# A change to a kernel

A Trainium2 kernel in Tile. Each change is traced through the code before it is run; then its result is given, and at the end why.

## The inputs

From the reference program:

~~~python
D_MODEL = 1024
BATCH = 1
SEQ = 512
DEPTH = 1
HEAD_DIM = 64
MIX_WIDTH = D_MODEL
NSA_HEADS = MIX_WIDTH // 2 // HEAD_DIM
NSA_KV_HEADS = 2
SWA_HEADS = MIX_WIDTH // 2 // HEAD_DIM
SWA_KV_HEADS = 2
CMP_BLOCK = 32
CMP_STRIDE = 16
CMP_HIDDEN = 256
SEL_BLOCK = 64
SEL_TOPK = 16
SEL_Q_CHUNK = 64
NSA_WINDOW = 512
SWA_WINDOW = 128
BAND_BLOCK = 128
N_NSA_BRANCHES = 3
D_FF = 2816
NORM_EPS = 1e-6
NEG_INF = -1e30
FORCE_SCORE = 1e9
ATTN_SCALE = HEAD_DIM ** -0.5
PROJ_SPLITS = (NSA_HEADS * HEAD_DIM, 2 * N_NSA_BRANCHES * NSA_KV_HEADS * HEAD_DIM, N_NSA_BRANCHES * NSA_HEADS, SWA_HEADS * HEAD_DIM, 2 * SWA_KV_HEADS * HEAD_DIM)
PROJ_WIDTH = sum(PROJ_SPLITS)
kernel_name = "hybrid_nsa_swa_sink_macaron_alibi"
_drawn_inputs = setup_inputs
def setup_inputs(seed: int = 0) -> dict:
    key = jax.random.key(seed)
    ks = jax.random.split(key, 24)
    L = DEPTH
    def nrm(k, shape, fan_in):
        return jax.random.normal(k, shape, jnp.float32) * fan_in ** -0.5
    def gain(k, shape):
        return 1.0 + 0.1 * jax.random.normal(k, shape, jnp.float32)
    return {
        'x': jax.random.normal(ks[0], (BATCH, SEQ, D_MODEL), jnp.float32),
        'ffn1_norm': gain(ks[1], (L, D_MODEL)),
        'ffn1_w_in': nrm(ks[2], (L, D_MODEL, 2 * D_FF), D_MODEL),
        'ffn1_w_out': nrm(ks[3], (L, D_FF, D_MODEL), D_FF),
        'mix_norm': gain(ks[4], (L, D_MODEL)),
        'w_mix_in': nrm(ks[5], (L, D_MODEL, PROJ_WIDTH), D_MODEL),
        'cmp_k_pos': 0.5 * jax.random.normal(ks[6], (L, CMP_BLOCK, HEAD_DIM), jnp.float32),
        'cmp_k_w1': nrm(ks[7], (L, CMP_BLOCK * HEAD_DIM, CMP_HIDDEN), CMP_BLOCK * HEAD_DIM),
        'cmp_k_b1': 0.02 * jax.random.normal(ks[8], (L, CMP_HIDDEN), jnp.float32),
        'cmp_k_w2': nrm(ks[9], (L, CMP_HIDDEN, HEAD_DIM), CMP_HIDDEN),
        'cmp_v_pos': 0.5 * jax.random.normal(ks[10], (L, CMP_BLOCK, HEAD_DIM), jnp.float32),
        'cmp_v_w1': nrm(ks[11], (L, CMP_BLOCK * HEAD_DIM, CMP_HIDDEN), CMP_BLOCK * HEAD_DIM),
        'cmp_v_b1': 0.02 * jax.random.normal(ks[12], (L, CMP_HIDDEN), jnp.float32),
        'cmp_v_w2': nrm(ks[13], (L, CMP_HIDDEN, HEAD_DIM), CMP_HIDDEN),
        'swa_sinks': 0.5 * jax.random.normal(ks[14], (L, SWA_HEADS), jnp.float32),
        'w_mix_out': nrm(ks[15], (L, MIX_WIDTH, D_MODEL), MIX_WIDTH),
        'ffn2_norm': gain(ks[16], (L, D_MODEL)),
        'ffn2_w_in': nrm(ks[17], (L, D_MODEL, 2 * D_FF), D_MODEL),
        'ffn2_w_out': nrm(ks[18], (L, D_FF, D_MODEL), D_FF),
        'final_norm': gain(ks[19], (D_MODEL,)),
    }
def setup_inputs(seed=0):
    import zlib
    import numpy as np
    out = dict(_drawn_inputs(seed))
    spreads = {}
    factors = {'cmp_k_pos': 5.06, 'cmp_k_b1': 8.0, 'cmp_v_b1': 8.0, 'swa_sinks': 4.455}
    for name, (base, spread) in spreads.items():
        noise = np.random.default_rng([zlib.crc32(name.encode()), seed]).standard_normal(out[name].shape)
        drawn = base * np.exp(spread * noise) if base else spread * noise
        out[name] = jnp.asarray(drawn.astype(out[name].dtype))
    for name, factor in factors.items():
        out[name] = (out[name] * factor).astype(out[name].dtype)
    return out
~~~

## The kernel

This version passes the check below.

~~~python
from contextlib import ExitStack
import numpy as np
import concourse.bass as bass
import concourse.tile as tile
from concourse import mybir
from concourse._compat import with_exitstack
F32 = mybir.dt.float32
F32R = mybir.dt.float32r
BF16 = mybir.dt.bfloat16
AF = mybir.ActivationFunctionType
ALU = mybir.AluOpType
AX = mybir.AxisListType
P = 128
T = 512
D = 1024
KB = D // P
DFF = 2816
FB = DFF // P
HD = 64
NCMP = 31
EPS = 1e-6
NEG = -1e33
ORD = ((0, 1, 2, 3), (0, 1, 2, 3))
NTMP, NRAW, NU = 10, 4, 27
ACT_R = (2,)
USE_POOL = ()
SH = (2.0, 0.5, 0.5, 0.5, 0.5, 0.5, 0.5, 0.5, 0.5)
C_ID, C_DIST, C_CMP, C_SWA, C_ROW, C_W = 0, 128, 640, 768, 896, 897
S_G1, S_GM, S_G2, S_GF, S_SINK, S_POS, S_B1, S_W = 0, 8, 16, 24, 32, 40, 72, 76
@with_exitstack
def tile_hybrid(ctx, tc, xT, f1_wi, f1_wo, wm_t, wm_n, cw1, cw2, small, wm_oa, wm_ob, wm_oc, f2_wi, f2_wo, const, out):
    nc = tc.nc
    V, A, G, PE = nc.vector, nc.scalar, nc.gpsimd, nc.tensor
    POOLS = {k: (G if k in USE_POOL else V) for k in ("sq", "wv", "wp", "wo", "win", "ql", "ol", "y")}
    sb = ctx.enter_context(tc.tile_pool(name="sb", bufs=1))
    psp = ctx.enter_context(tc.tile_pool(name="psp", bufs=1, space=bass.MemoryType.PSUM))
    NB = {"mm": 2, "sc": 3, "pt": 2, "pv": 1}
    def f(ap):
        return ap.bitcast(F32)
    def ps(tag="mm"):
        return psp.tile([P, 512], F32, tag=tag, name=tag, bufs=NB[tag])
    wide_ps = ["mm", "sc", "mm", "sc", "sc"]
    turn = [0]
    def ps_any():
        turn[0] += 1
        return ps(wide_ps[turn[0] % 5])
    def wide(dt=F32R):
        return sb.tile([P, 1056], dt, tag="u", name="u", bufs=NU)
    def unit(dt=F32R):
        return wide(dt)[:, :1024].rearrange("p (a t) -> p a t", a=2)
    def unit2():
        return sb.tile([P, 2, 512], F32R, tag="u2", name="u2", bufs=3)
    def tmp():
        return sb.tile([P, 512], F32, tag="tmp", name="tmp", bufs=NTMP)
    h = sb.tile([P, KB, 512], F32, tag="h", name="h")
    sm = sb.tile([P, S_W], F32, tag="sm", name="sm")
    nc.sync.dma_start(h[:, 0:1, :], xT[:, 0:1, :])
    nc.sync.dma_start(sm, small)
    ones = sb.tile([P, P], F32, tag="ones", name="ones")
    V.memset(ones, 1.0)
    epsc = sb.tile([P, 1], F32, tag="epsc", name="epsc")
    V.memset(epsc, EPS)
    A.copy(epsc, epsc)
    ident = sb.tile([P, P], F32, tag="ident", name="ident")
    rowm = sb.tile([P, 1], F32, tag="rowm", name="rowm")
    stream = []
    loaded, split = [], []
    AHEAD = NRAW
    def load_next(step=None):
        if stream:
            src, n, low = stream.pop(0)
            raw = sb.tile([P, 1024], F32, tag="raw", name="raw", bufs=AHEAD)
            for c0 in range(0, n, step or n):
                c = slice(c0, c0 + (step or n))
                nc.sync.dma_start(raw[:, c], src[:, c])
            loaded.append((raw, n, low))
    def split_next(step=None):
        if not loaded:
            load_next()
        if loaded:
            raw, n, low = loaded.pop(0)
            if low is None:
                split.append(raw)
                load_next()
                return
            wh = sb.tile([P, 1024], F32R, tag="wh", name="wh", bufs=2)
            wl = sb.tile([P, 1024], F32R, tag="wl", name="wl", bufs=2)
            for c0 in range(0, n, step or n):
                c = slice(c0, c0 + (step or n))
                A.copy(wh[:, c], raw[:, c])
                low.tensor_tensor(wl[:, c], raw[:, c], f(wh[:, c]), op=ALU.subtract)
            split.append((wh, wl))
            load_next()
    def next_w():
        while len(loaded) < AHEAD and stream:
            load_next()
        if not split:
            split_next()
        w = split.pop(0)
        split_next()
        return w
    for j in range(FB):
        stream += [(f1_wi[j, s], 1024, V) for s in range(2)]
    out_cols = [(0, 8), (8, 8), (16, 6)]
    for i in range(KB):
        stream += [(f1_wo[i, :, c * P : (c + n) * P], n * P, V) for c, n in out_cols]
    stream.append((wm_t[8], 1024, V))
    for b in range(4):
        stream.append((wm_n[b], 816, POOLS["wv"] if b % 2 else V))
    for b in (11, 12):
        stream.append((wm_t[b], 1024, V))
    VG = [V, POOLS["wp"]]
    for b in (9, 10, 0, 2):
        stream.append((wm_t[b], 1024, VG[b % 2]))
    stream += [(cw1[0, q], 1024, None) for q in range(4)]
    for b in (1, 3):
        stream.append((wm_t[b], 1024, VG[b // 2]))
    stream += [(cw1[1, q], 1024, None) for q in range(4)]
    for b in (4, 5, 6, 7):
        stream.append((wm_t[b], 1024, POOLS["wp"]))
    stream += [(wm_oa[c], 1024, POOLS["wo"]) for c in range(4)]
    stream += [(wm_ob[c], 1024, POOLS["wo"]) for c in range(2)]
    stream += [(wm_oc[c], 1024, V) for c in range(2)]
    for j in range(FB):
        stream += [(f2_wi[j, s], 1024, V) for s in range(2)]
    for i in range(KB):
        stream += [(f2_wo[i, :, c * P : (c + n) * P], n * P, V) for c, n in out_cols] * (2 if i == KB - 1 else 1)
    def parts(k, gcol, xs):
        gc = sm[:, gcol + k : gcol + k + 1]
        u = unit()
        xs.append(u)
        A.activation(u[:, 0, :], h[:, k, :], AF.Copy, scale=gc)
        V.scalar_tensor_tensor(u[:, 1, :], h[:, k, :], gc, f(u[:, 0, :]), op0=ALU.mult, op1=ALU.subtract)
    def squares(k, acc):
        if k == 0:
            A.activation(acc, h[:, k, :], AF.Square)
        else:
            sq = tmp()
            A.activation(sq, h[:, k, :], AF.Square)
            POOLS["sq"].tensor_tensor(acc, acc, sq, op=ALU.add)
    def feed(k, gcol, xs, acc):
        parts(k, gcol, xs)
        squares(k, acc)
    def new_acc():
        return sb.tile([P, 512], F32, tag="acc", name="acc", bufs=1)
    def rstd_bc(acc):
        s = ps("sc")
        PE.matmul(s, ones, acc, start=True, stop=True)
        rt = tmp()
        A.activation(rt, s, AF.Sqrt, scale=1.0 / D, bias=epsc[:, 0:1])
        bc = sb.tile([P, 512], F32, tag="bc", name="bc", bufs=1)
        V.reciprocal(bc, rt)
        return bc
    def mm3_steps(o, wh, wl, ks, xs, first, last):
        for q, k in ks:
            c = slice(q * P, (q + 1) * P)
            s0 = first and k == ks[0][1]
            s1 = last and k == ks[-1][1]
            PE.matmul(o, wh[:, c], xs[k][:, 0, :], start=s0, stop=False)
            PE.matmul(o, wh[:, c], xs[k][:, 1, :], start=False, stop=False)
            PE.matmul(o, wl[:, c], xs[k][:, 0, :], start=False, stop=s1)
            yield 0.65
    def run(gen):
        for _ in gen:
            pass
    def mm3(*a):
        run(mm3_steps(*a))
    state = {"squares": []}
    ALLK = [(k, k) for k in range(KB)]
    def ffn(xs, acc, gnext, want_x):
        bc = None
        gs, held = [], []
        def gated(pg, pu):
            z = tmp()
            V.tensor_tensor(z, pg, bc, op=ALU.mult)
            sg = tmp()
            A.activation(sg, z, AF.Silu)
            zu = tmp()
            V.tensor_tensor(zu, pu, bc, op=ALU.mult)
            gg = tmp()
            V.tensor_tensor(gg, zu, sg, op=ALU.mult)
            u = unit2() if len(gs) < 3 else unit()
            gs.append(u)
            A.copy(u[:, 0, :], gg)
            V.tensor_tensor(u[:, 1, :], gg, f(u[:, 0, :]), op=ALU.subtract)
        for j in range(FB):
            pz = []
            if state["squares"] and j == 0:
                two = [(split.pop(0), ps_any()) for _ in range(2)]
                pz = [o for _, o in two]
                steps = [mm3_steps(o, wh, wl, ALLK, xs, True, True) for (wh, wl), o in two]
                for _ in ALLK:
                    for g in steps:
                        next(g, None)
                for g in steps:
                    run(g)
                split_next()
                for _ in range(4):
                    squares(*state["squares"].pop(0))
            for s in range(2 - len(pz)):
                wh, wl = next_w()
                o = ps_any()
                mm3(o, wh, wl, ALLK, xs, True, True)
                pz.append(o)
                if bc is None:
                    todo = state["squares"]
                    for _ in range(4):
                        if todo:
                            squares(*todo.pop(0))
                    if not todo:
                        bc = rstd_bc(acc)
                        while held:
                            gated(*held.pop(0))
            if bc is None:
                held.append(pz)
            else:
                gated(*pz)
        if not want_x:
            return last_out(gs)
        nxs = []
        nacc = new_acc()
        for i in range(KB):
            o = ps_any()
            for c0, n in out_cols:
                wh, wl = next_w()
                mm3(o, wh, wl, [(q, c0 + q) for q in range(n)], gs, c0 == 0, c0 + n == FB)
            V.scalar_tensor_tensor(h[:, i, :], o, 0.5, h[:, i, :], op0=ALU.mult, op1=ALU.add)
            feed(i, gnext, nxs, nacc)
        return nxs, nacc
    def last_out(gs):
        sacc = new_acc()
        for i in range(KB - 1):
            o = ps_any()
            for c0, n in out_cols:
                wh, wl = next_w()
                mm3(o, wh, wl, [(q, c0 + q) for q in range(n)], gs, c0 == 0, c0 + n == FB)
            V.scalar_tensor_tensor(h[:, i, :], o, 0.5, h[:, i, :], op0=ALU.mult, op1=ALU.add)
            squares(i, sacc)
            A.activation(h[:, i, :], h[:, i, :], AF.Copy, scale=sm[:, S_GF + i : S_GF + i + 1])
        i = KB - 1
        gc = sm[:, S_GF + i : S_GF + i + 1]
        pend = None
        for t0 in (0, 256):
            ts = slice(t0, t0 + 256)
            o = ps_any()[:, :256]
            step = 0
            for c0, n in out_cols:
                wh, wl = next_w()
                for _ in mm3_steps(
                    o, wh, wl, [(q, c0 + q) for q in range(n)], [u[:, :, ts] for u in gs], c0 == 0, c0 + n == FB
                ):
                    step += 1
                    if pend is not None and step in (4, 9):
                        next(pend, None)
            V.scalar_tensor_tensor(h[:, i, ts], o, 0.5, h[:, i, ts], op0=ALU.mult, op1=ALU.add)
            sq = tmp()[:, :256]
            A.activation(sq, h[:, i, ts], AF.Square)
            pend = last_norm(t0, sacc, sq)
            V.tensor_scalar(h[:, i, ts], h[:, i, ts], gc, None, op0=ALU.mult)
        run(pend)
    def last_norm(t0, sacc, sq):
        ts = slice(t0, t0 + 256)
        pc = ps_any()
        for n in range(2):
            PE.matmul(pc[:, n : n + 1], sacc[:, t0 + n * P : t0 + (n + 1) * P], ones[:, 0:1], start=True, stop=False)
            PE.matmul(pc[:, n : n + 1], sq[:, n * P : (n + 1) * P], ones[:, 0:1], start=False, stop=True)
        rc = sb.tile([P, 2], F32, tag="rcl", name="rcl", bufs=2)
        A.activation(rc, pc[:, 0:2], AF.Sqrt, scale=1.0 / D, bias=epsc[:, 0:1])
        V.reciprocal(rc, rc)
        yield
        pb = ps_any()[:, :256]
        for n in range(2):
            PE.matmul(
                pb[:, n * P : (n + 1) * P], rc[:, n : n + 1].to_broadcast([P, P]), ident, start=True, stop=True
            )
        for k0 in range(0, KB, 2):
            y = tmp().rearrange("p (b t) -> p b t", b=2)
            for k in range(k0, k0 + 2):
                V.tensor_tensor(y[:, k - k0, :], h[:, k, ts], pb, op=ALU.mult)
            nc.sync.dma_start(out[:, k0 : k0 + 2, ts], y)
    acc = new_acc()
    xs = []
    first = []
    for _ in range(2):
        src, n, _e = stream.pop(0)
        raw = sb.tile([P, 1024], F32, tag="raw", name="raw", bufs=AHEAD)
        wh = sb.tile([P, 1024], F32R, tag="wh", name="wh", bufs=2)
        wl = sb.tile([P, 1024], F32R, tag="wl", name="wl", bufs=2)
        first.append((src, raw, wh, wl))
        split.append((wh, wl))
    def x_in(k, n):
        nc.sync.dma_start(h[:, k : k + n, :], xT[:, k : k + n, :])
    def w_in(j, c):
        nc.sync.dma_start(first[j][1][:, c], first[j][0][:, c])
    def w_parts(j, c):
        _s, raw, wh, wl = first[j]
        A.copy(wh[:, c], raw[:, c])
        V.tensor_tensor(wl[:, c], raw[:, c], f(wh[:, c]), op=ALU.subtract)
    ca, cb = slice(0, 512), slice(512, 1024)
    w_in(0, ca)
    x_in(1, 1)
    w_in(1, ca)
    x_in(2, 2)
    w_in(0, cb)
    w_in(1, cb)
    x_in(4, 2)
    x_in(6, 2)
    parts(0, S_G1, xs)
    w_parts(0, ca)
    parts(1, S_G1, xs)
    w_parts(1, ca)
    parts(2, S_G1, xs)
    parts(3, S_G1, xs)
    w_parts(0, cb)
    w_parts(1, cb)
    for k in range(4, KB):
        parts(k, S_G1, xs)
    state["squares"] = [(k, acc) for k in range(KB)]
    xs, acc = ffn(xs, acc, S_GM, True)
    cst = wide(F32)[:, :C_W]
    nc.sync.dma_start(cst, const)
    V.tensor_copy(ident, cst[:, C_ID : C_ID + P])
    V.tensor_copy(rowm, cst[:, C_ROW : C_ROW + 1])
    idb = sb.tile([P, P], BF16, tag="idb", name="idb")
    V.tensor_copy(idb, ident)
    swm = sb.tile([P, P], BF16, tag="swm", name="swm")
    V.tensor_copy(swm, cst[:, C_SWA : C_SWA + P])
    dist = sb.tile([P, 512], F32R, tag="dist", name="dist")
    V.tensor_copy(dist, cst[:, C_DIST : C_DIST + 512])
    diag = sb.tile([P, P], BF16, tag="diag", name="diag")
    V.tensor_copy(diag, cst[:, C_DIST + 384 : C_DIST + 512])
    dch = sb.tile([P, P], BF16, tag="dch", name="dch")
    V.tensor_copy(dch, cst[:, C_CMP : C_CMP + P])
    dcl = sb.tile([P, P], BF16, tag="dcl", name="dcl")
    V.tensor_tensor(dcl, cst[:, C_CMP : C_CMP + P], dch, op=ALU.subtract)
    def slopes(g):
        if state["slopes"][0] == g:
            return state["slopes"][1]
        a = sb.tile([P, 4, P], F32R, tag="sid", name="sid", bufs=1)
        b = sb.tile([P, 4, P], BF16, tag="sidb", name="sidb", bufs=1)
        for r in range(4):
            V.tensor_scalar(a[:, r, :], ident, 2.0 ** -(g * 4 + r + 1), None, op0=ALU.mult)
            V.tensor_scalar(b[:, r, :], ident, 2.0 ** -(g * 4 + r + 1), None, op0=ALU.mult)
        state["slopes"] = g, (a, b)
        return a, b
    state["slopes"] = None, None
    slopes(1)
    nsink = sb.tile([P, 8], F32, tag="nsink", name="nsink")
    V.tensor_scalar(nsink, sm[:, S_SINK : S_SINK + 8], -1.0, None, op0=ALU.mult)
    def norm_mix():
        state["bc"] = rstd_bc(acc)
        pc = ps("sc")
        for t in range(4):
            PE.matmul(pc[:, t : t + 1], acc[:, t * P : (t + 1) * P], ones[:, 0:1], start=True, stop=True)
        rc = sb.tile([P, 4], F32, tag="rc", name="rc")
        A.activation(rc, pc[:, 0:4], AF.Sqrt, scale=1.0 / D, bias=epsc[:, 0:1])
        rcol = sb.tile([P, 4], F32, tag="rcol", name="rcol")
        V.reciprocal(rcol, rc)
        state["rcol"] = rcol
    lo, hi = slice(0, HD), slice(HD, P)
    def proj(b, o):
        wh, wl = next_w()
        yield from mm3_steps(o, wh, wl, ALLK, xs, True, True)
        if "bc" not in state:
            norm_mix()
    CV = sb.tile([32, 2, 2, HD], F32R, tag="cv", name="cv")
    def compressed(kv):
        o = ps()
        yield from proj(kv, o)
        kr = tmp().rearrange("p (g s) -> p g s", g=2)
        for g in range(2):
            rows = slice(g * HD, (g + 1) * HD)
            for par in range(2):
                V.tensor_tensor(
                    kr[par * HD : (par + 1) * HD, g, :],
                    o[rows, :].rearrange("p (s two) -> p two s", two=2)[:, par, :],
                    state["bc"][rows, :].rearrange("p (s two) -> p two s", two=2)[:, par, :],
                    op=ALU.mult,
                )
        fr = unit(F32)
        for mh in range(2):
            c = S_POS + kv * 16 + mh * 8
            V.tensor_tensor(
                fr[:, mh, :].rearrange("p (b m) -> p b m", m=8),
                kr.rearrange("p g (b m) -> p (g b) m", m=8),
                sm[:, c : c + 8].unsqueeze(1).to_broadcast([P, 64, 8]),
                op=ALU.add,
            )
        state["win", kv] = fr
    def network(kv):
        frv = state["win", kv].rearrange("p a (g s) -> p a g s", g=2)
        o = ps()
        w2 = tmp()[:, :P]
        nc.sync.dma_start(w2, cw2[kv])
        hT = sb.tile([P, 2, 62], F32, tag="hT", name="hT", bufs=2)
        for c in range(2):
            oc = o[:, c * 64 : c * 64 + 62]
            for mh in range(2):
                w = next_w()
                for mm in range(8):
                    m = mh * 8 + mm
                    PE.matmul(
                        oc, w[:, mm * P : (mm + 1) * P], frv[:, mh, :, m : m + 241 : 8], start=m == 0, stop=m == 15
                    )
                    if mm % 4 == 3:
                        yield 0.86
            b1 = sm[:, S_B1 + kv * 2 + c : S_B1 + kv * 2 + c + 1]
            V.tensor_scalar(hT[:, c, :], oc, b1, None, op0=ALU.add)
        x = hT.rearrange("p c n -> p (c n)")
        y = tmp()[:, :124]
        V.tensor_tensor(y, x, x, op=ALU.mult)
        V.tensor_scalar(y, y, 0.044715, 1.0, op0=ALU.mult, op1=ALU.add)
        V.tensor_tensor(y, y, x, op=ALU.mult)
        A.activation(y, y, AF.Exp, scale=-2.0 * (2.0 / np.pi) ** 0.5)
        V.tensor_scalar(y, y, 1.0, None, op0=ALU.add)
        V.reciprocal(y, y)
        V.tensor_tensor(x, x, y, op=ALU.mult)
        state["hT", kv] = hT, w2.rearrange("p (c d) -> p c d", c=2)
    def network_o(kv):
        hT, w2 = state["hT", kv]
        po = ps()
        if kv == 0:
            for c in range(2):
                PE.matmul(po[:HD, :62], w2[:, c, :], hT[:, c, :], start=c == 0, stop=c == 1)
            kc = tmp()
            V.memset(kc[:HD, :64], 0.0)
            V.tensor_copy(
                kc[:HD, :64].rearrange("p (g c) -> p g c", g=2)[:, :, :NCMP],
                po[:HD, :62].rearrange("p (g c) -> p g c", g=2),
            )
            for g in range(2):
                put_key(kc[:HD, g * 32 : g * 32 + 32], 0, KT[g][0][:, 512:544], KT[g][1][:, 512:544])
        else:
            vc = tmp()
            V.memset(vc[:32, :128], 0.0)
            for g in range(2):
                for c in range(2):
                    PE.matmul(
                        po[:NCMP, g * HD : (g + 1) * HD], hT[:, c, g * NCMP : (g + 1) * NCMP], w2[:, c, :],
                        start=c == 0, stop=c == 1,
                    )
            V.tensor_copy(vc[:NCMP, :128], po[:NCMP, :128])
            vcv = vc[:32, :128].rearrange("p (g d) -> p g d", g=2)
            A.copy(CV[:, :, 0, :], vcv)
            V.tensor_tensor(CV[:, :, 1, :], vcv, f(CV[:, :, 0, :]), op=ALU.subtract)
        yield 0.6
    KT = []
    SK = []
    def put_key(src, g, k1, k2):
        own = slice(g * HD, (g + 1) * HD)
        oth = slice((1 - g) * HD, (2 - g) * HD)
        A.copy(k1[own], src)
        V.tensor_tensor(k2[own], src, f(k1[own]), op=ALU.subtract)
        nc.sync.dma_start(f(k1[oth]), f(k1[own]))
        nc.sync.dma_start(f(k2[oth]), f(k2[own]))
    def keys(b, kind):
        o = ps()
        yield from proj(b, o)
        if kind == "b":
            SK.extend([unit(), unit()])
        elif not KT:
            KT.extend([[wide(), wide()], [wide(), wide()]])
        kz = tmp()
        V.tensor_tensor(kz, o, state["bc"], op=ALU.mult)
        for g in range(2):
            rows = slice(g * HD, (g + 1) * HD)
            if kind == "b":
                put_key(kz[rows, :], g, SK[0][:, g, :], SK[1][:, g, :])
            else:
                c = 544 if kind == "w" else 0
                put_key(kz[rows, :], g, KT[g][0][:, c : c + 512], KT[g][1][:, c : c + 512])
    VT = []
    ge = sb.tile([P, 4, 24], F32, tag="ge", name="ge")
    def values():
        os_ = [ps("sc"), ps("pt"), ps("sc"), ps("pt")]
        for q in range(4):
            wh, wl = next_w()
            for kk in range(2):
                k = 2 * q + kk
                c = slice(kk * 408, kk * 408 + 408)
                for t in range(4):
                    ts = slice(t * P, (t + 1) * P)
                    o = os_[t][:, :408]
                    PE.matmul(o, xs[k][:, 0, ts], wh[:, c], start=k == 0, stop=False)
                    PE.matmul(o, xs[k][:, 0, ts], wl[:, c], start=False, stop=False)
                    PE.matmul(o, xs[k][:, 1, ts], wh[:, c], start=False, stop=k == KB - 1)
                    yield 0.52
        for _ in range(3):
            VT.append(wide()[:, :1024].rearrange("p (t g a d) -> p t g a d", t=4, g=2, a=2))
        for t in range(4):
            o = os_[t]
            rcol = state["rcol"][:, t : t + 1]
            for n in (2, 0, 1):
                ov = o[:, n * P : (n + 1) * P].rearrange("p (g d) -> p g d", g=2)
                A.activation(VT[n][:, t, :, 0, :], ov, AF.Copy, scale=rcol)
                V.scalar_tensor_tensor(
                    VT[n][:, t, :, 1, :], ov, rcol, f(VT[n][:, t, :, 0, :]), op0=ALU.mult, op1=ALU.subtract
                )
            V.tensor_scalar(ge[:, t, :], o[:, 384:408], rcol, None, op0=ALU.mult)
        A.activation(ge, ge, AF.Exp, scale=-1.0)
        V.tensor_scalar(ge, ge, 1.0, None, op0=ALU.add)
    Q = {}
    def queries(b):
        o = ps()
        yield from proj(b, o)
        z = tmp()
        V.scalar_tensor_tensor(z, o, HD ** -0.5, state["bc"], op0=ALU.mult, op1=ALU.mult)
        q = unit()
        A.copy(q[lo, 0, :], z[lo, :])
        V.tensor_tensor(q[hi, 0, :], z[lo, :], f(q[lo, 0, :]), op=ALU.subtract)
        A.copy(q[hi, 1, :], z[hi, :])
        POOLS["ql"].tensor_tensor(q[lo, 1, :], z[hi, :], f(q[hi, 1, :]), op=ALU.subtract)
        Q[b] = q
    OB = [None] * 8
    def score(o, q, r, i, k1, k2):
        qs = slice(i * P, (i + 1) * P)
        PE.matmul(o, q[:, r % 2, qs], k1, start=True, stop=False)
        PE.matmul(o, q[:, r % 2, qs], k2, start=False, stop=False)
    def small_t(n, name):
        return sb.tile([P, n], F32, tag="st" + name, name=name, bufs=3)
    def transposed(pl, rows, cols):
        pt = ps("pt")
        for r in range(4):
            PE.transpose(pt[:rows, r * P : (r + 1) * P], pl[r][:, cols], ident)
        u = unit2()
        A.copy(u[:rows, 0, :], pt[:rows, :])
        V.tensor_tensor(u[:rows, 1, :], pt[:rows, :], f(u[:rows, 0, :]), op=ALU.subtract)
        return u
    def put_o(pv, kb0, i):
        low = tmp()
        A.copy(low[lo, :], pv[hi, :])
        pvv = pv.rearrange("p (a two t) -> p a two t", a=2, two=2)
        lov = low.rearrange("p (a two t) -> p a two t", a=2, two=2)
        ob = tmp()[:, :256].rearrange("p (a t) -> p a t", a=2)
        for par in range(2):
            V.tensor_tensor(ob[par * HD : (par + 1) * HD], pvv[lo, :, par, :], lov[lo, :, par, :], op=ALU.add)
        ts = slice(i * P, (i + 1) * P)
        for a in range(2):
            if OB[kb0 + a] is None:
                OB[kb0 + a] = unit()
            u = OB[kb0 + a]
            A.copy(u[:, 0, ts], ob[:, a, :])
            POOLS["ol"].tensor_tensor(u[:, 1, ts], ob[:, a, :], f(u[:, 0, ts]), op=ALU.subtract)
    def times_values(work, pv, first, last):
        ahead = None
        for n in range(len(work) + 1):
            if n < len(work):
                pl, cols, rows, v = work[n]
                cur = transposed(pl, rows, cols), rows, v
                if n == 0:
                    yield 0.44
            else:
                cur = None
            if ahead is not None:
                u, rows, v = ahead
                a = first and n == 1
                b = last and n == len(work)
                PE.matmul(pv, v, u[:rows, 0, :], start=a, stop=False)
                PE.matmul(pv, v, u[:rows, 1, :], start=False, stop=b)
                yield 0.87 if n < len(work) else 0.43
            ahead = cur
    class Nsa:
        def __init__(self, g, i, br):
            self.g, self.i, self.br = g, i, br
        def scores(self):
            g, i, br = self.g, self.i, self.br
            W = P * (i + 1)
            sid, sidb = slopes(g)
            k1, k2 = KT[g]
            c0, c1 = ((0, 12), (0, 4), (4, 12))[br]
            nm, su = small_t(12, "nm"), small_t(12, "su")
            self.p, self.c = [], None
            if br != 1:
                self.c = sb.tile([P, 4, 32], F32, tag="cmp", name="cmp", bufs=2)
            oc4 = ps("sc") if br == 2 and i == 3 else None
            def soft(o, j, p):
                V.tensor_reduce(nm[:, j : j + 1], o, axis=AX.X, op=ALU.max, negate=True)
                A.activation(p, o, AF.Exp, bias=nm[:, j : j + 1], accum_out=su[:, j : j + 1])
            def bias(o):
                if i == 0:
                    PE.matmul(o, sidb[:, r, :], diag, start=False, stop=True)
                else:
                    PE.matmul(o, sid[:, r, :], dist[:, 512 - W :], start=False, stop=True)
            def bias_c(o, stop):
                c = slice(i * 32, i * 32 + 32)
                PE.matmul(o, sidb[:, r, :], dch[:, c], start=False, stop=False)
                PE.matmul(o, sidb[:, r, :], dcl[:, c], start=False, stop=stop)
            def seg(k):
                return k[:, :1024].rearrange("p (a b) -> p a b", a=2)[:, :, :160]
            for r in range(4):
                q = Q[4 + 2 * g + r // 2]
                o = ps("sc")
                p = tmp()[:, : 2 * W if br == 0 else W]
                if br == 0:
                    score(o[:, :320], q, r, i, seg(k1), seg(k2))
                    bias_c(o[:, 160:192], False)
                    PE.matmul(o[:, 0:128], sidb[:, r, :], diag, start=False, stop=False)
                    PE.matmul(o[:, 192:320], sidb[:, r, :], diag, start=False, stop=True)
                    V.tensor_reduce(
                        nm[:, r : r + 8 : 4], o[:, :384].rearrange("p (a b) -> p a b", a=2)[:, :, :P],
                        axis=AX.X, op=ALU.max, negate=True,
                    )
                    for b in range(2):
                        j = 4 * b + r
                        A.activation(
                            p[:, b * P : (b + 1) * P], o[:, 192 * b : 192 * b + P], AF.Exp,
                            bias=nm[:, j : j + 1], accum_out=su[:, j : j + 1],
                        )
                    oc = o[:, 160:192]
                elif br == 1:
                    o = o[:, :W]
                    score(o, q, r, i, k1[:, :W], k2[:, :W])
                    bias(o)
                    soft(o, r, p)
                elif i < 3:
                    score(o[:, : W + 32], q, r, i, k1[:, 512 : 544 + W], k2[:, 512 : 544 + W])
                    oc = o[:, 0:32]
                    bias_c(oc, False)
                    o = o[:, 32 : W + 32]
                    bias(o)
                    soft(o, 4 + r, p)
                else:
                    oc = oc4[:, r * 32 : r * 32 + 32]
                    score(oc, q, r, i, k1[:, 512:544], k2[:, 512:544])
                    bias_c(oc, True)
                    score(o, q, r, i, k1[:, 544:1056], k2[:, 544:1056])
                    bias(o)
                    soft(o, 4 + r, p)
                if br != 1:
                    soft(oc, 8 + r, self.c[:, r, :])
                self.p.append(p)
                if r < 3:
                    yield (0.4, 0.4, 0.5, 0.65)[i]
            V.tensor_tensor(su[:, c0:c1], su[:, c0:c1], ge[:, i, g * 12 + c0 : g * 12 + c1], op=ALU.mult)
            V.reciprocal(su[:, c0:c1], su[:, c0:c1])
            for r in range(4):
                p = self.p[r]
                if br == 0:
                    pv = p.rearrange("p (a b) -> p a b", a=2)
                    V.tensor_tensor(
                        pv, pv, su[:, r : r + 8 : 4].unsqueeze(2).to_broadcast([P, 2, P]), op=ALU.mult
                    )
                elif r in ACT_R:
                    A.activation(p, p, AF.Copy, scale=su[:, c0 + r : c0 + r + 1])
                else:
                    V.tensor_scalar(p, p, su[:, c0 + r : c0 + r + 1], None, op0=ALU.mult)
            if br != 1:
                if i == 0:
                    V.tensor_scalar(su[:, 8:12], su[:, 8:12], rowm, None, op0=ALU.mult)
                V.tensor_tensor(self.c, self.c, su[:, 8:12].unsqueeze(2).to_broadcast([P, 4, 32]), op=ALU.mult)
            yield (0.4, 0.4, 0.5, 0.65)[i]
        def outputs(self):
            g, i, br = self.g, self.i, self.br
            if br != 2:
                state["pv"] = ps("pv")
            pv = state["pv"]
            def values_of(b, kb):
                return VT[b][:, kb, g].rearrange("p a d -> p (a d)")
            if br == 0:
                work = [(self.p, slice(b * P, (b + 1) * P), P, values_of(b, 0)) for b in range(2)]
            else:
                work = [(self.p, slice(kb * P, (kb + 1) * P), P, values_of(br - 1, kb)) for kb in range(i + 1)]
            if br != 1:
                cl = [self.c[:, r, :] for r in range(4)]
                work.append((cl, slice(0, 32), 32, CV[:, g].rearrange("p a d -> p (a d)")))
            yield from times_values(work, pv, br != 2, br != 1)
            if br != 1:
                put_o(pv, g * 2, i)
    class Swa:
        def __init__(self, g, i):
            self.g, self.i = g, i
            self.W = P if i == 0 else 2 * P
            self.c0 = 0 if i == 0 else (i - 1) * P
        def scores(self):
            g, i, W, c0 = self.g, self.i, self.W, self.c0
            sid, sidb = slopes(g)
            nm, su, es = small_t(12, "nm"), small_t(12, "su"), small_t(4, "es")
            sink = nsink[:, g * 4 : g * 4 + 4]
            os_ = []
            for pr in range(2):
                bank = ps("sc")
                for rr in range(2):
                    r = pr * 2 + rr
                    o = bank[:, rr * 256 : rr * 256 + W]
                    score(o, Q[9 + 2 * g + pr], r, i, SK[0][:, g, c0 : c0 + W], SK[1][:, g, c0 : c0 + W])
                    if i == 0:
                        PE.matmul(o, sidb[:, r, :], diag, start=False, stop=True)
                    else:
                        PE.matmul(o, sid[:, r, :], dist[:, 256:512], start=False, stop=False)
                        PE.matmul(o[:, :P], idb, swm, start=False, stop=True)
                    os_.append(o)
                    yield 0.4
                V.tensor_reduce(
                    nm[:, pr * 2 : pr * 2 + 2], bank.rearrange("p (a b) -> p a b", a=2)[:, :, :W],
                    axis=AX.X, op=ALU.max, negate=True,
                )
                if pr == 0:
                    V.tensor_tensor(nm[:, 0:2], nm[:, 0:2], sink[:, 0:2], op=ALU.min)
                else:
                    V.tensor_tensor(nm[:, 2:4], nm[:, 2:4], sink[:, 2:4], op=ALU.min)
            V.tensor_tensor(es, nm[:, :4], sink, op=ALU.subtract)
            self.p = []
            for r in range(4):
                a = tmp()[:, :W]
                A.activation(a, os_[r], AF.Exp, bias=nm[:, r : r + 1], accum_out=su[:, r : r + 1])
                self.p.append(a)
            A.activation(es, es, AF.Exp)
            V.tensor_tensor(su[:, :4], su[:, :4], es, op=ALU.add)
            V.reciprocal(su[:, :4], su[:, :4])
            for r in range(4):
                V.tensor_scalar(self.p[r], self.p[r], su[:, r : r + 1], None, op0=ALU.mult)
            yield 0
        def outputs(self):
            g, i, W, c0 = self.g, self.i, self.W, self.c0
            pv = ps("pv")
            work = [
                (self.p, slice(n * P, (n + 1) * P), P, VT[2][:, c0 // P + n, g].rearrange("p a d -> p (a d)"))
                for n in range(W // P)
            ]
            yield from times_values(work, pv, True, True)
            put_o(pv, 4 + g * 2, i)
    def mix_out(kbs, last):
        n = len(kbs)
        per = KB // n
        for c in range(KB // per):
            wh, wl = next_w()
            for j in range(per):
                i = c * per + j
                o = ps()
                yield from mm3_steps(o, wh, wl, [(j * n + q, kb) for q, kb in enumerate(kbs)], OB, True, True)
                V.tensor_tensor(h[:, i, :], o, h[:, i, :], op=ALU.add)
                if last:
                    feed(i, S_G2, nxs, nacc)
    done = set()
    fillers = []
    def piece(name, gen, needs=()):
        fillers.append((name, gen, needs))
    def advance():
        while fillers:
            name, gen, needs = fillers[0]
            if not all(n in done for n in needs):
                return None
            d = next(gen, None)
            if d is not None:
                return d
            done.add(name)
            fillers.pop(0)
        return None
    def attend(stages):
        owed = [0.0]
        def step(gen, share):
            d = next(gen, None)
            if d is None:
                return False
            owed[0] += d * share
            while owed[0] > 0:
                t = advance()
                if t is None:
                    owed[0] = 0.0
                    break
                owed[0] -= t
            return True
        prev = None
        for s in stages + [None]:
            if s is not None:
                while not all(n in done for n in s.needs):
                    assert advance() is not None or all(n in done for n in s.needs)
            sc = s.scores() if s is not None else iter(())
            ou = prev.outputs() if prev is not None else iter(())
            share = (s or prev).share
            step(sc, share)
            step(sc, share)
            a = b = True
            while a or b:
                b = step(ou, share)
                a = step(sc, share)
            if prev is not None:
                done.add(prev.name)
            prev = s
    run(keys(8, "b"))
    run(values())
    run(queries(11))
    run(queries(12))
    piece("q9", queries(9))
    piece("q10", queries(10))
    piece("c0", compressed(0))
    piece("ks", keys(2, "s"))
    piece("n0", network(0))
    piece("c1", compressed(1))
    piece("kw", keys(3, "w"))
    piece("o0", network_o(0))
    piece("n1", network(1))
    piece("q4", queries(4))
    piece("q5", queries(5))
    piece("o1", network_o(1))
    piece("q6", queries(6))
    piece("q7", queries(7))
    piece("oa", mix_out((4, 5, 6, 7), False), [("s", 0, 3)])
    piece("ob", mix_out((0, 1), False), [("n", 0, ORD[0][-1], 2 if ORD[0][-1] else 0)])
    nxs = []
    nacc = new_acc()
    stages = []
    for g in (1, 0):
        for i in range(4):
            s = Swa(g, i)
            s.name, s.needs, s.share = ("s", g, i), [] if g else ["q10"], SH[0]
            stages.append(s)
    for g in range(2):
        for i in ORD[g]:
            for b in (1, 2) if i else (0,):
                s = Nsa(g, i, b)
                s.name, s.needs, s.share = ("n", g, i, b), ["q7"] if g else ["o1"], SH[1 + 4 * g + i]
                stages.append(s)
    attend(stages)
    while advance() is not None:
        pass
    run(mix_out((2, 3), True))
    ffn(nxs, nacc, S_GF, False)
def _consts():
    c = np.zeros((P, C_W), np.float32)
    c[:, C_ID : C_ID + P] = np.eye(P)
    q = np.arange(P)[:, None]
    d = np.arange(512)[None, :] - 384 - q
    c[:, C_DIST : C_DIST + 512] = np.where(d <= 0, d, NEG)
    for i in range(4):
        dc = 16 * np.arange(32)[None, :] + 31 - (128 * i + q)
        ok = (dc <= 0) & (np.arange(32)[None, :] < NCMP)
        c[:, C_CMP + 32 * i : C_CMP + 32 * i + 32] = np.where(ok, dc, NEG)
    c[:, C_SWA : C_SWA + P] = np.where(np.arange(P)[None, :] > q, 0.0, NEG)
    c[:, C_ROW] = (np.arange(P) >= 31).astype(np.float32)
    return c
def _layout(inp):
    a = {k: np.asarray(v) for k, v in inp.items()}
    con = np.ascontiguousarray
    def kxp(w):
        k = w.shape[0] // P
        return w.reshape(k, P, -1)
    r = {}
    r["xT"] = con(a["x"][0].T.reshape(KB, P, T).transpose(1, 0, 2))
    for n, p in (("f1", "ffn1"), ("f2", "ffn2")):
        w = a[p + "_w_in"][0].reshape(KB, P, 2, FB, P)
        r[n + "_wi"] = con(w.transpose(3, 2, 1, 0, 4).reshape(FB, 2, P, KB * P))
        w = a[p + "_w_out"][0].reshape(FB, P, KB, P)
        r[n + "_wo"] = con(w.transpose(2, 1, 0, 3).reshape(KB, P, FB * P))
    w = a["w_mix_in"][0]
    starts = [512, 640, 768, 1024, 0, 128, 256, 384, 1816, 1304, 1432, 1560, 1688]
    r["wm_t"] = con(np.stack([kxp(w[:, s : s + P]).transpose(1, 0, 2).reshape(P, KB * P) for s in starts]))
    gate = w[:, 1280:1304].reshape(D, 2, 4, 3)[:, :, :, [1, 2, 0]].transpose(0, 1, 3, 2).reshape(D, 24)
    n = np.concatenate([w[:, 896:1024], w[:, 1152:1280], w[:, 1944:2072], gate], axis=1)
    r["wm_n"] = con(n.reshape(4, 2, P, 408).transpose(0, 2, 1, 3).reshape(4, P, 816))
    w1 = np.stack([a["cmp_k_w1"][0], a["cmp_v_w1"][0]])
    r["cw1"] = con(w1.reshape(2, 2, 8, P, 2, P).transpose(0, 4, 1, 3, 2, 5).reshape(2, 4, P, 1024))
    w2 = np.stack([a["cmp_k_w2"][0], a["cmp_v_w2"][0]])
    r["cw2"] = con(w2.reshape(2, 2, P, HD).transpose(0, 2, 1, 3).reshape(2, P, P))
    s = np.zeros((P, S_W), np.float32)
    for c, n in ((S_G1, "ffn1_norm"), (S_GM, "mix_norm"), (S_G2, "ffn2_norm"), (S_GF, "final_norm")):
        s[:, c : c + KB] = a[n].reshape(KB, P).T
    s[:, S_SINK : S_SINK + 8] = a["swa_sinks"][0][None, :]
    for kv, n in enumerate(("cmp_k_pos", "cmp_v_pos")):
        p = a[n][0].reshape(16, 2, HD).transpose(1, 2, 0).reshape(P, 16)
        s[:, S_POS + 16 * kv : S_POS + 16 * kv + 16] = p
    for kv, n in enumerate(("cmp_k_b1", "cmp_v_b1")):
        s[:, S_B1 + 2 * kv : S_B1 + 2 * kv + 2] = a[n][0].reshape(2, P).T
    r["small"] = s
    w = a["w_mix_out"][0].reshape(KB, P, KB, P)
    for n, kbs in (("wm_oa", (4, 5, 6, 7)), ("wm_ob", (0, 1)), ("wm_oc", (2, 3))):
        per = KB // len(kbs)
        v = w[list(kbs)].reshape(len(kbs), P, KB // per, per, P)
        r[n] = con(v.transpose(2, 1, 3, 0, 4).reshape(KB // per, P, KB * P))
    r["const"] = _consts()
    return r
def _unpack(o):
    return o.transpose(2, 1, 0).reshape(T, D)
OUT_SHAPE = (P, KB, T)
_ORDER = ["xT", "f1_wi", "f1_wo", "wm_t", "wm_n", "cw1", "cw2", "small", "wm_oa", "wm_ob", "wm_oc", "f2_wi", "f2_wo", "const"]
def kernel(**inputs):
    import concourse.bacc as _bacc
    from concourse.bass_utils import run_bass_kernel_spmd as _run
    lay = _layout(inputs)
    nc = _bacc.Bacc("TRN2", target_bir_lowering=False, num_devices=1)
    arrays, args = {}, []
    for name in _ORDER:
        arr = lay[name]
        arrays[f"in_{name}_dram"] = arr
        args.append(
            nc.dram_tensor(f"in_{name}_dram", arr.shape, mybir.dt.from_np(arr.dtype), kind="ExternalInput").ap()
        )
    args.append(nc.dram_tensor("out_0_dram", (P, KB, T), F32, kind="ExternalOutput").ap())
    with tile.TileContext(nc) as tc:
        tile_hybrid(tc, *args)
    r = _run(nc, [arrays], core_ids=[0])
    o = np.asarray(r.results[0]["out_0_dram"])
    return np.ascontiguousarray(_unpack(o))[None]
~~~

## The check

Each version is built for the chip and then run in the instruction-level simulator with its race detector on. The run must end, and the outputs must be finite and agree with the reference within bounds. A version can fail by a data race, a semaphore race, a deadlock, NaN or inf, wrong values, a read of memory that it has not written, or a refusal by the build. The simulator fills memory that was never written with NaN and refuses most reads of bytes that still belong to an earlier tile. Tile gives a tile its slot at its first write; tiles of one tag take their slots in the order in which the code first writes them, while other ready work may be reordered; a deadlock over slots is found when the kernel is built. The race detector takes semaphore waits and drains, with what follows from them, as order. Queue order serves between TensorE's matmuls and transposes, except in the row-tile case below; on another engine it does not order a compute instruction's write after an earlier compute instruction's read, whatever the distance. It also counts as data races, when nothing orders them, two engines on one PSUM bank and 32-partition quadrant, reads included; two matmuls from different row tiles of one tiling mode into one bank and quadrant; and two Pool instructions in which different Q7 cores both read or both write the same 16 partitions, the cores being counted from each operand's start partition. A wait on an engine's compute instruction covers its earlier compute instructions. Most reads of SBUF or PSUM bytes last written under another tensor's name are refused, padding included.

## Change 1, to the kernel above

~~~diff
--- before.py
+++ after.py
@@ -22,6 +22,8 @@
 NEG = -1e33
 ORD = ((0, 1, 2, 3), (0, 1, 2, 3))
 NTMP, NRAW, NU = 10, 4, 27
+NT = {"mm": "ps", "pt": "ps"}
+NB = {"ps": 4, "sc": 3, "pv": 1}
 ACT_R = (2,)
 USE_POOL = ()
 SH = (2.0, 0.5, 0.5, 0.5, 0.5, 0.5, 0.5, 0.5, 0.5)
@@ -34,11 +36,10 @@
     POOLS = {k: (G if k in USE_POOL else V) for k in ("sq", "wv", "wp", "wo", "win", "ql", "ol", "y")}
     sb = ctx.enter_context(tc.tile_pool(name="sb", bufs=1))
     psp = ctx.enter_context(tc.tile_pool(name="psp", bufs=1, space=bass.MemoryType.PSUM))
-    NB = {"mm": 2, "sc": 3, "pt": 2, "pv": 1}
     def f(ap):
         return ap.bitcast(F32)
     def ps(tag="mm"):
-        return psp.tile([P, 512], F32, tag=tag, name=tag, bufs=NB[tag])
+        return psp.tile([P, 512], F32, tag=NT.get(tag, tag), name=NT.get(tag, tag), bufs=NB[NT.get(tag, tag)])
     wide_ps = ["mm", "sc", "mm", "sc", "sc"]
     turn = [0]
     def ps_any():
@@ -143,13 +144,23 @@
         squares(k, acc)
     def new_acc():
         return sb.tile([P, 512], F32, tag="acc", name="acc", bufs=1)
-    def rstd_bc(acc):
-        s = ps("sc")
-        PE.matmul(s, ones, acc, start=True, stop=True)
-        rt = tmp()
-        A.activation(rt, s, AF.Sqrt, scale=1.0 / D, bias=epsc[:, 0:1])
+    def rstd_col(acc):
+        pc = ps("sc")
+        for t in range(4):
+            PE.matmul(pc[:, t : t + 1], acc[:, t * P : (t + 1) * P], ones[:, 0:1], start=True, stop=True)
+        rc = sb.tile([P, 4], F32, tag="rc", name="rc", bufs=2)
+        A.activation(rc, pc[:, 0:4], AF.Sqrt, scale=1.0 / D, bias=epsc[:, 0:1])
+        rcol = sb.tile([P, 4], F32, tag="rcol", name="rcol", bufs=2)
+        V.reciprocal(rcol, rc)
+        return rcol
+    def rstd_bc(rcol):
+        pb = ps("sc")
+        for t in range(4):
+            PE.matmul(
+                pb[:, t * P : (t + 1) * P], rcol[:, t : t + 1].to_broadcast([P, P]), ident, start=True, stop=True
+            )
         bc = sb.tile([P, 512], F32, tag="bc", name="bc", bufs=1)
-        V.reciprocal(bc, rt)
+        A.copy(bc, pb)
         return bc
     def mm3_steps(o, wh, wl, ks, xs, first, last):
         for q, k in ks:
@@ -168,7 +179,7 @@
     state = {"squares": []}
     ALLK = [(k, k) for k in range(KB)]
     def ffn(xs, acc, gnext, want_x):
-        bc = None
+        bc = rcol = None
         gs, held = [], []
         def gated(pg, pu):
             z = tmp()
@@ -207,8 +218,10 @@
                     for _ in range(4):
                         if todo:
                             squares(*todo.pop(0))
-                    if not todo:
-                        bc = rstd_bc(acc)
+                    if not todo and rcol is None:
+                        rcol = rstd_col(acc)
+                    elif rcol is not None:
+                        bc = rstd_bc(rcol)
                         while held:
                             gated(*held.pop(0))
             if bc is None:
@@ -305,6 +318,7 @@
     w_in(1, cb)
     x_in(4, 2)
     x_in(6, 2)
+    nc.sync.dma_start(ident, const[:, C_ID : C_ID + P])
     parts(0, S_G1, xs)
     w_parts(0, ca)
     parts(1, S_G1, xs)
@@ -319,7 +333,6 @@
     xs, acc = ffn(xs, acc, S_GM, True)
     cst = wide(F32)[:, :C_W]
     nc.sync.dma_start(cst, const)
-    V.tensor_copy(ident, cst[:, C_ID : C_ID + P])
     V.tensor_copy(rowm, cst[:, C_ROW : C_ROW + 1])
     idb = sb.tile([P, P], BF16, tag="idb", name="idb")
     V.tensor_copy(idb, ident)
@@ -347,22 +360,10 @@
     slopes(1)
     nsink = sb.tile([P, 8], F32, tag="nsink", name="nsink")
     V.tensor_scalar(nsink, sm[:, S_SINK : S_SINK + 8], -1.0, None, op0=ALU.mult)
-    def norm_mix():
-        state["bc"] = rstd_bc(acc)
-        pc = ps("sc")
-        for t in range(4):
-            PE.matmul(pc[:, t : t + 1], acc[:, t * P : (t + 1) * P], ones[:, 0:1], start=True, stop=True)
-        rc = sb.tile([P, 4], F32, tag="rc", name="rc")
-        A.activation(rc, pc[:, 0:4], AF.Sqrt, scale=1.0 / D, bias=epsc[:, 0:1])
-        rcol = sb.tile([P, 4], F32, tag="rcol", name="rcol")
-        V.reciprocal(rcol, rc)
-        state["rcol"] = rcol
     lo, hi = slice(0, HD), slice(HD, P)
     def proj(b, o):
         wh, wl = next_w()
         yield from mm3_steps(o, wh, wl, ALLK, xs, True, True)
-        if "bc" not in state:
-            norm_mix()
     CV = sb.tile([32, 2, 2, HD], F32R, tag="cv", name="cv")
     def compressed(kv):
         o = ps()
@@ -777,8 +778,15 @@
             if prev is not None:
                 done.add(prev.name)
             prev = s
-    run(keys(8, "b"))
-    run(values())
+    kb, vals = keys(8, "b"), values()
+    for _ in ALLK:
+        next(kb)
+    state["rcol"] = rstd_col(acc)
+    for _ in range(8):
+        next(vals)
+    state["bc"] = rstd_bc(state["rcol"])
+    run(kb)
+    run(vals)
     run(queries(11))
     run(queries(12))
     piece("q9", queries(9))
~~~

### Trace

1. The diff in order:
- Constants: `NT` maps "mm" and "pt" to "ps". `NB` becomes "ps" 4, "sc" 3, "pv" 1.
- `ps`: tag, name and bufs go through `NT`, and tiles stay `[P, 512]` F32.
- `rstd_bc(acc)` is split. `rstd_col` uses one "sc" bank plus `rc` and `rcol` with bufs=2. `rstd_bc(rcol)` uses one "sc" bank, reads `ident`, and writes `bc` with `A.copy`.
- `ffn`: `rcol` is a new local. The column step and the broadcast step fall on two successive trips.
- `ident` is loaded by DMA from `const` before ffn1, and its copy from `cst` goes.
- `norm_mix` and its call in `proj` go.
- Before `attend`, `kb` and `vals` are interleaved around the two norm steps.

2. Bank count. A `[P, 512]` F32 tile is 2048 bytes, one bank. 4 + 3 + 1 = 8 banks, and the old total was 2 + 3 + 2 + 1 = 8. PSUM has 8 banks per partition, so the space closes.

3. New operands.
- In `rstd_col`, the stationary is `acc[:, t*P:(t+1)*P]`, 128 columns, and the moving operand is `ones[:, 0:1]`, both F32 in SBUF. The output is column t, with token t*128+p on partition p. `A.activation(rc, pc[:, 0:4], AF.Sqrt, ...)` reads PSUM and writes SBUF.
- In `rstd_bc`, `rcol[:, t : t + 1].to_broadcast([P, P])` is the stationary, `last_norm`'s form. Output [m, n] = sum over k of rcol[k, t] * ident[k, n] = rcol[n, t], the wanted row broadcast.
- Each matmul has `start=True` in one bank. That clears bits, not data, and no group adds later, so finished columns stay (the Trainium skill's page "PSUM — Partial Sum Buffer" says that only bits are cleared).
- All operands are legal and the values are right.

4. Who writes `ident` before its first read? `nc.sync.dma_start(ident, const[:, C_ID : C_ID + P])` stands before ffn1. Source and destination are both [128, 128] F32. Tile orders that DMA before the matmuls that read the tile. `slopes(1)` and `V.tensor_copy(idb, ident)` come later and find the same bytes. This closes.

5. The `ffn` loop by hand in ffn1. `turn[0]` starts at 0 and only `ps_any` moves it. The tag is `wide_ps[turn[0] % 5]`, with the increment first: turn 1 gives "sc", turn 2 "mm", turn 3 "sc", turn 4 "sc", turn 5 "mm".
- j=0: `state["squares"]` holds 8 entries, so the `two` branch runs. Turn 1 gives o1 on "sc" and turn 2 gives o2 on "mm", now "ps". Four squares are popped and 4 remain. `pz` has two entries, so `range(2 - len(pz))` is empty. `bc is None`, so `held.append(pz)`.
- j=1, s=0: turn 3 gives o3 on "sc". Four squares are popped and `todo` is empty. `if not todo and rcol is None` holds, so `rstd_col(acc)` runs and pc takes "sc".
- j=1, s=1: turn 4 gives o4 on "sc". `bc` is still None, so `elif rcol is not None` runs `rstd_bc(rcol)`, and pb asks for "sc".
- Only after that does `gated(*held.pop(0))` read o1 and o2, and then `gated(*pz)` read o3 and o4.

6. Are three "sc" slots enough for that order? First writes of the tag go o1, o3, pc, o4, pb.
- o1 takes slot 0, o3 slot 1, pc slot 2.
- pc is last read by the Sqrt activation into `rc`, so slot 2 frees and o4 takes it.
- pb then needs one of slots 0, 1 and 2, held by o1, o3 and o4.
- o1 is released after `V.tensor_tensor(z, pg, bc, op=ALU.mult)` for j=0.
- o3 is released after the same line for j=1.
- o4 is released after `V.tensor_tensor(zu, pu, bc, op=ALU.mult)` for j=1.
- All three read `bc`, which `A.copy(bc, pb)` writes, and that needs pb's matmuls.

The cycle is: pb waits for a slot, the slot waits for `gated`, `gated` waits for `bc`, and `bc` waits for pb.

7. Could another order escape? If pb were first written before o4, it would take slot 2 after pc, and `bc` would be made. Tiles of one tag are first written in code order, though, and `o = ps_any()` with `mm3` for o4 precedes `rstd_bc(rcol)`. Could the larger "ps" tag help? At that moment "ps" holds only o2, with three slots free, but `pb = ps("sc")` names "sc", which `NT` leaves alone. No way out is found.

8. Why the old order worked, as a check of the count. Before the change the first writes were o1, o3, s, all three slots. `s` sat between o3 and o4, so `bc` came at j=1, s=0. The held pair was then gated and o1's slot was freed before o4 was needed. Same counts, no cycle. The change puts both pc and o4 before the last tile that `bc` needs.

9. ffn2 has `state["squares"]` empty: at j=0, s=0 makes `rcol` and s=1 makes `bc`. At most two projection tiles are then waiting, so one "sc" slot is open for pc and then pb. This instance closes, and the fault is in ffn1 alone.

10. The mix prologue.
- `mm3_steps` yields once per k, so eight `next(kb)` emit all 24 matmuls without leaving the generator, and `keys` reads `state["bc"]` only at `run(kb)`.
- Eight `next(vals)` cover q=0, with kk=0,1 and t=0..3.
- "sc" order is pc, os_[0], os_[2], pb, and pb takes pc's slot. "ps" holds the keys tile, os_[1] and os_[3], three of four.
- `state["rcol"]` exists before the tail of `values`.
- Weight order is unchanged: one `next_w` by `kb`, then those of `vals`.

This closes.

11. Later "ps" use: `transposed` takes one bank at a time, with at most two live in `times_values`. Filler projections hold one and release it before the next filler. In `rstd_col`, two `rc` and two `rcol` slots for tiles of 16 bytes a partition add little. `bc` has one slot, and each earlier holder's reads come before the new write in code. No further cycle appears.

12. Weighing. Steps 3, 4 and 10 find values, writers and the prologue sound. Step 6 finds a slot cycle on "sc" in the second trip of ffn1. It depends on no timing, since the three holders all need `bc` and first-write order is fixed. It is met while the kernel is being built, before any value or race could show. The forecast is a deadlock over PSUM slots.

Verdict before the run: it deadlocks (chance of passing: 3 in 100).

### Result

The version deadlocked.

~~~text
DeadlockException: Deadlock detected!
Tile sid_3231 (needed by I-3233, InstTensorScalarPtr from kernel.py::355) is waiting for a slot of tag 'sid' (without tag= or offset=, a tile's tag is its name) of pool 'sb' (bufs=1); all of that tag's slots are held by sid_2516.
Tile sidb_3232 (needed by I-3234, InstTensorScalarPtr from kernel.py::356) is waiting for a slot of tag 'sidb' (without tag= or offset=, a tile's tag is its name) of pool 'sb' (bufs=1); all of that tag's slots are held by sidb_2517.
Tile sc_277 (needed by I-278, InstMatmult from kernel.py::159) is waiting for a slot of tag 'sc' (without tag= or offset=, a tile's tag is its name) of pool 'psp' (bufs=3); all of that tag's slots are held by sc_120, sc_200, sc_252.
Tile wh_410 (needed by I-412, InstTensorCopy from kernel.py::91) is waiting for a slot of tag 'wh' (without tag= or offset=, a tile's tag is its name) of pool 'sb' (bufs=2); all of that tag's slots are held by wh_306, wh_379.
Tile raw_414 (needed by I-415, InstDMACopy from kernel.py::76) is waiting for a slot of tag 'raw' (without tag= or offset=, a tile's tag is its name) of pool 'sb' (bufs=4); all of that tag's slots are held by raw_250, raw_310, raw_341, raw_383.
If the tiles on a line above must be live at the same time, raise bufs= for their tag or give some of them another tag.
  line 897, in kernel: with tile.TileContext(nc) as tc:
~~~

## Trying a fix

Step 6 found it: `sc_277` at line 159 is `pb`, while `sc_120`, `sc_200` and `sc_252` are o1, o3 and o4. The `sid`, `sidb`, `wh` and `raw` lines come from later work stuck behind it. `pb` needs a bank outside "sc".

~~~diff
--- before.py
+++ after.py
@@ -155,5 +155,5 @@
         return rcol
     def rstd_bc(rcol):
-        pb = ps("sc")
+        pb = ps()
         for t in range(4):
             PE.matmul(
~~~

In ffn1 `pb` now joins o2 in "ps", two of four slots, so `bc` can be made and o1, o3 and o4 freed. The mix prologue is tightest: the keys tile, `os_[1]`, `os_[3]` and `pb` fill "ps" exactly, and `A.copy(bc, pb)` needs none of the others' releases. ffn2 closes too. PSUM stays at eight banks. A later fault hidden by the deadlock is the remaining risk, judged small. Chance of passing: 92 in 100.

The patched version passed the check.

The run confirms that `pb` on "ps" breaks the cycle and that the full tag in the mix prologue still closes; the patched version was not run on a chip. The patch cures the fault and keeps the whole change. It gives up the spare "ps" slot there while `pb` is live. `NB` with "sc" 4 and "ps" 3 would also give `pb` a slot, but was not run.

## Why change 1 failed

A tile whose result frees the holders of a tag needs a slot that does not wait on that result. The rule comes from the stated slot behaviour of Tile together with the code, and the message and the passing run confirm it. Before the change, `bc` was made right after turn 3, so its tile took the third "sc" slot before turn 4 asked for one.

On a chip. The build stops while the instructions are being ordered, so no program exists and nothing reaches a chip.

The trace in hindsight. The forecast of a deadlock was right. Steps 5 and 6 decided the case with the order of first writes, and step 8 rightly names what protected the original.

The patched version settles that `ident` by DMA, the merged "ps" tag with 4 slots, the split norm and the interleaved prologue hold up under the check. `pc` stayed on "sc" and passed there. Steps 9 and 10 also placed `pb` on "sc" in ffn2 and in the prologue. The failing build did not settle that part, and the patch moved `pb` to "ps", so it stays not run; in the prologue "ps" now holds four tiles where step 10 counted three.

To carry over. When a value that frees held tiles is itself made through a tile of their tag, list the tag's first writes up to that tile, and count the holders whose release depends on the value. They must leave at least one slot of the tag for it.
